# A change to a kernel

A Trainium2 kernel in Tile. Each change is traced through the code before it is run; then its result is given, and at the end why.

## The inputs

From the reference program:

~~~python
D_MODEL = 1024
BATCH = 1
SEQ = 256
DEPTH = 1
CHUNK = 64
N_MEM = 256
N_BRANCH = 4
MIX_W = D_MODEL // 2
CONV_WIDTH = 31
GLA_H = 4
GLA_DK = MIX_W // (2 * GLA_H)
GLA_DV = MIX_W // GLA_H
GLA_LOWRANK = 16
GLA_TAU = 16.0
SB_DH = 64
SB_H = MIX_W // SB_DH
SB_BLOCK = 128
LRU_BLOCKS = 8
LRU_BW = MIX_W // LRU_BLOCKS
LRU_CONV = 4
LRU_C = 8.0
MEM_H = 4
MEM_DH = D_MODEL // MEM_H
N_EXPERTS = 32
TOP_K = 4
MOE_FF = D_MODEL
SWIGLU_LIMIT = 7.0
SWIGLU_ALPHA = 1.702
MOE_BLOCK = 128
LN_EPS = 1e-5
DEEPNORM_ALPHA = (2 * DEPTH) ** 0.25
DEEPNORM_BETA = (8 * DEPTH) ** -0.25
IN_SIZES = (MIX_W, MIX_W,
            GLA_H * GLA_DK, GLA_H * GLA_DK, GLA_H * GLA_DV, GLA_H * GLA_DV, GLA_LOWRANK,
            SB_H * SB_DH, SB_H * SB_DH, SB_H * SB_DH,
            MIX_W, MIX_W,
            N_BRANCH * D_MODEL)
IN_COLS = sum(IN_SIZES)
SPLIT_POINTS = tuple(int(v) for v in np.cumsum(IN_SIZES)[:-1])
kernel_name = "hybrid_streaming_encoder_deepnorm_moe"
~~~

The reference program's inputs, by name, type and shape:

~~~text
x: float32 [1, 256, 1024]
mem: float32 [1, 256, 1024]
ln0_g: float32 [1024]
ln0_b: float32 [1024]
w_in: float32 [1, 1024, 9232]
b_in: float32 [1, 9232]
conv_a_w: float32 [1, 31, 512]
conv_a_b: float32 [1, 512]
ln_a_g: float32 [1, 512]
ln_a_b: float32 [1, 512]
gla_wa2: float32 [1, 16, 256]
gla_ba: float32 [1, 256]
gla_norm_g: float32 [1, 128]
conv_d_w: float32 [1, 4, 512]
conv_d_b: float32 [1, 512]
lru_wa: float32 [1, 8, 64, 64]
lru_ba: float32 [1, 512]
lru_wx: float32 [1, 8, 64, 64]
lru_bx: float32 [1, 512]
lru_lambda: float32 [1, 512]
w_branch: float32 [1, 4, 512, 1024]
w_out: float32 [1, 1024, 1024]
b_out: float32 [1, 1024]
ln1_g: float32 [1, 1024]
ln1_b: float32 [1, 1024]
ca_wq: float32 [1, 1024, 1024]
ca_wk: float32 [1, 1024, 1024]
ca_wv: float32 [1, 1024, 1024]
ca_wo: float32 [1, 1024, 1024]
ln2_g: float32 [1, 1024]
ln2_b: float32 [1, 1024]
router_w: float32 [1, 1024, 32]
router_b: float32 [1, 32]
moe_w1: float32 [1, 32, 1024, 2048]
moe_b1: float32 [1, 32, 2048]
moe_w2: float32 [1, 32, 1024, 1024]
moe_b2: float32 [1, 32, 1024]
ln3_g: float32 [1, 1024]
ln3_b: float32 [1, 1024]
~~~

## The kernel

This version passes the check below. Parts that the changes do not touch are left out, as marked.

~~~python
from contextlib import ExitStack
import concourse.bass as bass
import concourse.tile as tile
from concourse import mybir
from concourse._compat import with_exitstack
F32 = mybir.dt.float32
F32R = mybir.dt.float32r
BF16 = mybir.dt.bfloat16
I32 = mybir.dt.int32
AF = mybir.ActivationFunctionType
ALU = mybir.AluOpType
AX = mybir.AxisListType
ET = mybir.EngineType
PSUM = bass.MemoryType.PSUM
P = 128
D = 1024
T = 256
NT = 2
KD = 8
NE = 32
# ... lines 21 to 27 left out
ALPHA = 2.0 ** 0.25
# ... lines 29 to 34 left out
for _name, _w in (("b0", 20), ("b1", 52), ("blr", 1), ("ln0g", 8), ("ln0b", 8), ("caw", 124), ("cab", 4),
# ... lines 36 to 41 left out
def hybrid_layer_kernel(ctx: ExitStack, tc: tile.TileContext, t, dbg=None):
    nc = tc.nc
    V, A, G, PE, S = nc.vector, nc.scalar, nc.gpsimd, nc.tensor, nc.sync
    ctx.enter_context(tc.manual_schedule())
    def dump(name, ap):
        if dbg and name in dbg:
            S.dma_start(dbg[name], ap)
    xrow = t["x"].rearrange("b (n p) d -> p (b n) d", p=P)
    cp = ctx.enter_context(tc.tile_pool(name="consts", bufs=1))
    slots = {}
    def open_ring(names, **kw):
        pool = ctx.enter_context(tc.tile_pool(name="ring_" + names[0], bufs=1, reuse_waits="tile", **kw))
        slots.update((n, pool) for n in names)
    def slot(where, shape, name, dt=F32):
        return slots[where].tile(shape, dt, tag=where, name=name)
    def hi_lo(where, name, n=2 * D):
        w = slot(where, [P, 2, n], name, F32R)
        return w[:, 0, :], w[:, 1, :]
    def by_k(pair):
        return tuple(a.rearrange("p (k t) -> p k t", k=KD) for a in pair)
    open_ring(["m", "raw0", "raw1", "W0", "W1", "W2"])
    pre = ctx.enter_context(ExitStack())
    pmm = pre.enter_context(tc.tile_pool(name="pmm", bufs=2, space=PSUM, reuse_waits="tile"))
    pax = pre.enter_context(tc.tile_pool(name="pax", bufs=2, space=PSUM, reuse_waits="tile"))
    pzs = ExitStack()
    pz = pzs.enter_context(tc.tile_pool(name="pz", bufs=4, space=PSUM, side="right", reuse_waits="tile"))
# ... lines 68 to 77 stand in the diff
        return cols[:rows, o:o + 1]
    def bias_col(c):
        return col("b0", c // P) if c < 2560 else col("b1", (c - 2576) // P)
    ident = cp.tile([P, P], F32, name="ident")
    G.memset(ident, 0.0)
    G.affine_select(out=ident, in_=ident, compare_op=ALU.not_equal, fill=1.0, base=0, pattern=[[-1, P]],
                    channel_multiplier=1)
    eps = cp.tile([P, 1], F32, name="eps")
    G.memset(eps, EPS)
    def aggr(pool, st, tag):
        mv = pool.tile([P, 2], F32, tag=tag + "mv", name=tag + "mv", bufs=2)
        V.bn_aggr(mv, st)
        rstd = pool.tile([P, 1], F32, tag=tag + "rs", name=tag + "rs", bufs=2)
        A.activation(rstd, mv[:, 1:2], AF.Sqrt, bias=eps)
        return mv[:, 0:1], rstd
    def norm(x, mean, rstd):
        V.reciprocal(rstd, rstd)
        V.tensor_scalar(x, x, mean, rstd, ALU.subtract, ALU.mult)
    def split(src, hi, lo):
        A.copy(hi, src)
        V.tensor_tensor(lo, src, hi.bitcast(F32), ALU.subtract)
    def mm3(out, wa, xa, ks, first=True, last=True):
        (wh, wl), (xh, xl) = wa, xa
        for i in ks:
            PE.matmul(out, wh(i), xh(i), start=first and i == ks[0], stop=False)
        for i in ks:
            PE.matmul(out, wh(i), xl(i), start=False, stop=False)
        for i in ks:
            PE.matmul(out, wl(i), xh(i), start=False, stop=last and i == ks[-1])
    class Unit:
        def __init__(self, src, k, c, run):
            self.src, self.k, self.c, self.run = src, k, c, run
            self.i = len(queue)
        def load(self):
            where = "m" if self.i == 2 else f"raw{(self.i - (self.i > 2)) % 2}"
            self.raw = slot(where, [P, self.k * self.c], "w_f")
            S.dma_start(self.raw, self.src)
        def split(self):
            hi, lo = hi_lo(f"W{self.i % 3}", "w_hl")
            n = self.k * self.c * POOL_PART // 16
# ... lines 118 to 124 stand in the diff
                G.tensor_tensor(lo[:, :n], self.raw[:, :n], hi.bitcast(F32)[:, :n], ALU.subtract)
            if n < self.k * self.c:
                V.tensor_tensor(lo[:, n:], self.raw[:, n:], hi.bitcast(F32)[:, n:], ALU.subtract)
            self.w = tuple(a.rearrange("p (k c) -> p k c", k=self.k) for a in (hi, lo))
    queue = []
    chains, conv, heavy = [], [None], []
    def advance():
        for c in sorted(chains, key=lambda c: c is conv[0]):
            if c is conv[0] and heavy:
                heavy.pop()
                continue
            try:
                next(c)
            except StopIteration:
                chains.remove(c)
    def finish(c):
        while c in chains:
            advance()
    st_ = {"load": 0, "split": 0, "done": 0}
    def prime(nl, ns):
        while st_["load"] < min(nl, len(queue)):
            queue[st_["load"]].load()
            st_["load"] += 1
        while st_["split"] < min(ns, len(queue)):
            queue[st_["split"]].split()
            st_["split"] += 1
    def step(n=1):
        for _ in range(n):
            i = st_["done"]
            prime(i + 3, i + 2)
            advance()
            prime(i + 4, i + 3)
            r = queue[i].run(queue[i].w)
            next(r)
            advance()
            for _ in r:
                pass
            st_["done"] += 1
    def cm(ps, j, w, x, k, off=0):
        sl = slice(off + j * P, off + (j + 1) * P)
        mm3(ps[:, j, :], (lambda i: w[0][:, i, sl], lambda i: w[1][:, i, sl]),
            (lambda i: x[0][:, i, :], lambda i: x[1][:, i, :]), range(k))
    def tm(ps, n, w, x, k):
        sl = slice(n * P, (n + 1) * P)
        mm3(ps[:, n, :], (lambda i: x[0][:, i, sl], lambda i: x[1][:, i, sl]),
            (lambda i: w[0][:, i, :], lambda i: w[1][:, i, :]), range(k))
    pms, pmi = [(pz, "z")], [0]
    def psum():
        pool, tag = pms[pmi[0] % len(pms)]
        pmi[0] += 1
        return pool.tile([P, 2, T], F32, tag=tag, name="ps_mm")
    def to_cm(xn, n, dst, g, b, alloc=None):
        for q in range(2):
            ps = alloc() if alloc else pax.tile([P, 4, P], F32, tag="ax", name="ps_tr")
            for j in range(4):
                k = 4 * q + j
                PE.transpose(ps[:, j, :], xn[:, k * P:(k + 1) * P], ident)
            for j in range(4):
                k = 4 * q + j
                o = dst[:, k, n * P:(n + 1) * P]
                if q:
                    V.tensor_scalar(o, ps[:, j, :], col(g, k), col(b, k), ALU.mult, ALU.add)
                else:
                    A.activation(o, ps[:, j, :], AF.Identity, bias=col(b, k), scale=col(g, k))
# ... lines 189 to 192 left out
    def unit_in(q, f, token_major=False):
        def run(w):
            ps = psum()
            for j in range(2):
                (tm if token_major else cm)(ps, j, w, hx, KD)
                if j == 0:
                    yield
            f(ps)
        queue.append(Unit(wi[q], KD, 256, run))
# ... lines 202 to 204 left out
    held = {}
# ... lines 206 to 209 left out
    def eva_g(q):
        def f(ps):
            sg = ttile(ap, 512, "a_sg").rearrange("p (b t) -> p b t", b=2)
            for j in range(2):
                c = 2 * q + j
                A.activation(sg[:, j, :], ps[:, j, :], AF.Sigmoid, bias=bias_col(512 + c * P))
                V.scalar_tensor_tensor(u[:, c, 30:286], held["v", q][:, j, :], bias_col(c * P), sg[:, j, :], ALU.add, ALU.mult)
        return f
    def ttile(pool, n, tag, bufs=None, dt=F32):
        return pool.tile([P, n], dt, tag=tag, name=tag, bufs=bufs)
    def b4(a):
# ... lines 221 to 236 stand in the diff
            V.bn_stats(sts[n][:, j, :], xt[n][:, j * 512:(j + 1) * 512])
        mr0.append(aggr(cp, sts[n], "l0"))
# ... lines 239 to 253 stand in the diff
    G.memset(ones, 1.0 / 512.0)
    nones = bp.tile([P, P], F32, name="nones")
    G.memset(nones, -1.0)
    ntri = bp.tile([P, P], F32, name="ntri")
    G.affine_select(out=ntri, in_=nones, compare_op=ALU.is_ge, fill=0.0, base=0, pattern=[[-1, P]],
                    channel_multiplier=1)
    identb = bp.tile([P, P], BF16, name="identb")
    G.tensor_copy(identb, ident)
    zmask = bp.tile([P, 3, P], BF16, name="zmask")
    G.memset(zmask, 0.0)
    for j in (0, 2):
        G.affine_select(out=zmask[:, j, :], in_=zmask[:, j, :], compare_op=ALU.is_gt, fill=NEG, base=0,
                        pattern=[[1, P]], channel_multiplier=-1)
    cmaskf = bp.tile([P, P], F32, name="cmaskf")
    G.memset(cmaskf, 1.0)
    G.affine_select(out=cmaskf, in_=cmaskf, compare_op=ALU.is_ge, fill=0.0, base=0, pattern=[[1, P]],
                    channel_multiplier=-1)
# ... lines 271 to 281 left out
    def small_loads():
        S.dma_start(wlr, t["w_lr"])
        S.dma_start(wa2, t["gla_wa2"])
        S.dma_start(bb[:, 0, :], t["b_in"][0:1, 1536:2048].to_broadcast([P, 512]))
        S.dma_start(bb[:, 1, :], t["b_in"][0:1, 3600:4112].to_broadcast([P, 512]))
        for m in range(2):
            for par in range(2):
                S.dma_start(lru[par * 64:(par + 1) * 64, m], t[("lru_wa", "lru_wx")[m]].rearrange("(j q) c d -> q c j d", q=2)[par])
    ap = br.enter_context(tc.tile_pool(name="br_a", bufs=1))
# ... lines 291 to 293 left out
    def ysplit(n, src):
        yh[n] = ap.tile([P, 4, T], F32R, tag="yhi", bufs=2, name=f"yh{n}")
        yl[n] = ap.tile([P, 4, T], F32R, tag="ylo", bufs=2, name=f"yl{n}")
        split(src, yh[n], yl[n])
# ... lines 298 to 310 left out
    def chain_a():
# ... lines 312 to 315 left out
        V.tensor_tensor(ca, ca, ps_m[:, None, :].to_broadcast([P, 4, T]), ALU.subtract)
# ... lines 317 to 326 left out
        V.tensor_tensor(ca, ca, rs[:, None, :].to_broadcast([P, 4, T]), ALU.mult)
# ... lines 328 to 331 left out
        A.activation(sq, ca, AF.Sigmoid)
# ... lines 333 to 337 left out
    xc_ = br.enter_context(ExitStack())
    tcp = xc_.enter_context(tc.tile_pool(name="br_c", bufs=1, reuse_waits="tile"))
# ... lines 340 to 351 left out
    def ec_v(q):
        def f(ps):
            V.tensor_tensor(vc[:, :, q * 256:(q + 1) * 256], ps,
                            bb[:, 1:2, q * 256:(q + 1) * 256].to_broadcast([P, 2, 256]), ALU.add)
        return f
    zm = zmask.rearrange("p a b -> p (a b)")
    def chain_c():
        yh[2] = ap.tile([P, 4, T], F32R, tag="yhi", bufs=2, name="yh2")
        yl[2] = ap.tile([P, 4, T], F32R, tag="ylo", bufs=2, name="yl2")
        prev = None
        for hp in range(5):
            args, sps = [], []
            if hp < 4:
                for par in range(2):
                    rows = slice(par * 64, par * 64 + 64)
                    arg = pz.tile([P, 384], F32, tag="z", name="ps_z")
                    PE.matmul(arg[:, 0:256], kc[rows, hp, 0:P], qc[rows, hp, :], start=True, stop=False, skip_group_check=True)
                    PE.matmul(arg[:, 256:384], kc[rows, hp, P:T], qc[rows, hp, P:T], start=False, stop=False, skip_group_check=True)
                    args.append(arg)
                for arg in args:
# ... lines 372 to 374 left out
                    sps.append(ab)
            yield
            ws = []
            if prev is not None:
                for arg in prev:
                    w = ttile(tcp, 384, "c_w", 2)
                    A.activation(w, arg, AF.Exp)
                    ws.append(w)
# ... lines 383 to 387 left out
            for arg, ab in zip(args, sps):
# ... lines 389 to 392 left out
            for arg, ab in zip(args, sps):
                PE.matmul(arg, ntri, ab, start=False, stop=False, skip_group_check=True)
                PE.matmul(arg[:, P:T], nones, ab[:, 256:384], start=False, stop=True, skip_group_check=True)
            if prev is not None:
# ... lines 397 to 402 left out
                split(ps, yh[2][:, hp - 1, :], yl[2][:, hp - 1, :])
            prev = args
            yield
    xs = ctx.enter_context(ExitStack())
    tb = xs.enter_context(tc.tile_pool(name="br_b", bufs=1, side="right", reuse_waits="tile"))
# ... lines 408 to 411 left out
    def chain_b0():
        split(wlr, wlr_hi, wlr_lo)
# ... lines 414 to 426 left out
        for j in range(2):
            sl = slice(j * T, (j + 1) * T)
            V.tensor_scalar(e1[:, sl], ps_x[:, j, :], col("gba", j), 0.0, ALU.add, ALU.min)
            A.activation(e2[:, sl], ps_x[:, j, :], AF.Abs, bias=col("gba", j))
        A.activation(e2, e2, AF.Exp, scale=-1.0)
        A.activation(e2, e2, AF.Ln, bias=1.0)
        yield
        yield
        V.tensor_tensor(e1, e1, e2, ALU.subtract)
        V.tensor_tensor_scan(b16, rst, e1, 0.0, ALU.mult, ALU.add)
        b3 = b16.rearrange("p (c s) -> p c s", s=64)
        V.tensor_tensor(e3.rearrange("p (c s) -> p c s", s=64), b3[:, :, 63:64].to_broadcast([P, 8, 64]), b3, ALU.subtract)
        A.activation(e1, b16, AF.Exp, scale=1.0 / 16.0)
        A.activation(e2, b16, AF.Exp, scale=-1.0 / 16.0)
        A.activation(e3, e3, AF.Exp, scale=1.0 / 16.0)
    def eb_q(ps):
        for j in range(2):
            V.scalar_tensor_tensor(qd[:, j, :], ps[:, j, :], bias_col(1024 + j * P), e1[:, j * T:(j + 1) * T], ALU.add, ALU.mult)
        chains.append(chain_b())
# ... lines 446 to 449 left out
    def eb_v(q):
        def f(ps):
            V.tensor_tensor(vb[:, :, q * 256:(q + 1) * 256], ps,
                            bb[:, 0:1, q * 256:(q + 1) * 256].to_broadcast([P, 2, 256]), ALU.add)
        return f
    def eb_r(q):
        def f(ps):
            for j in range(2):
                c = 2 * q + j
                A.activation(sil[:, c, :], ps[:, j, :], AF.Sigmoid, bias=bias_col(2048 + c * P))
# ... lines 460 to 464 left out
    def chain_b():
# ... lines 466 to 469 left out
        for par in range(2):
            ps = pax.tile([P, 4, P], F32, tag="ax", name="ps_st")
            rows = slice(par * 64, (par + 1) * 64)
            for n in range(NT):
                for j in range(2):
                    tk = slice(n * P, (n + 1) * P)
# ... lines 476 to 482 left out
        ps = pax.tile([P, 4, P], F32, tag="ax", name="ps_ke")
# ... lines 484 to 486 left out
        A.copy(ket, ps.rearrange("p (n j) c -> p n j c", n=NT))
# ... lines 488 to 491 left out
        for c in range(3):
            ps = pax.tile([P, 2, P], F32, tag="ax", name="ps_kv")
            n, rows = c // 2, slice((c % 2) * 64, (c % 2) * 64 + 64)
# ... lines 495 to 505 left out
        for n in range(NT):
            for par in range(2):
                hr = slice(par * 64, par * 64 + 64)
# ... lines 509 to 518 left out
                A.copy(ob[:, n].rearrange("p (j q) v -> p q j v", q=2)[:, par], ps)
# ... lines 520 to 533 left out
        G.tensor_tensor(obf, obf, ms[:, :, None].to_broadcast([P, 8, P]), ALU.mult)
# ... lines 535 to 537 left out
        while not sil_ready:
            yield
        yb = b4(ttile(tb, 4 * T, "st"))
        for n in range(NT):
            ps = psum().rearrange("p a (b c) -> p (a b) c", c=P)
# ... lines 543 to 549 left out
    td = xs.enter_context(tc.tile_pool(name="br_d", bufs=1, side="right", reuse_waits="tile"))
# ... lines 551 to 559 left out
    def ed_g(q):
        def f(ps):
            for j in range(2):
                A.activation(gl[:, 2 * q + j, :], ps[:, j, :], AF.Gelu_apprx_tanh, bias=bias_col(4624 + q * 256 + j * P))
            if q == 1:
                gl_ready.append(1)
        return f
    gl_ready = []
    def chain_d():
# ... lines 569 to 578 left out
        A.activation(l_e, l_e, AF.Exp, scale=-1.0)
# ... lines 580 to 592 left out
        while len(chains_c_done) < 2:
            yield
            yield
        t2 = xd2.enter_context(tc.tile_pool(name="br_d2", bufs=1, reuse_waits="tile"))
        dr, di, th = (b4(ttile(t2, 4 * T, n)) for n in ("d_r", "d_i", "d_th"))
        ri = (dr, di)
        for m in range(2):
            for q in range(2):
                ps = psum()
                for j in range(2):
                    c = 2 * q + j
                    for par in range(2):
                        rows = slice(par * 64, (par + 1) * 64)
                        PE.matmul(ps[rows, j, :], lru[rows, m, c, :], xc[rows, c, :], start=True, stop=True,
                                  skip_group_check=True)
                for j in range(2):
                    c = 2 * q + j
                    A.activation(ri[m][:, c, :], ps[:, j, :], AF.Sigmoid, bias=col(("lba", "lbx")[m], c))
# ... lines 611 to 621 left out
        heavy.append(1)
        V.scalar_tensor_tensor(th, di, 1.0, th, ALU.add, ALU.mult)
        A.activation(th, th, AF.Sqrt, scale=-1.0)
# ... lines 625 to 627 left out
        heavy.append(1)
# ... lines 629 to 633 left out
        while not gl_ready:
            yield
            yield
        heavy.append(1)
# ... lines 638 to 641 left out
        heavy.append(1)
        ysplit(3, th)
    def unit_gate(n, q):
        def run(w):
            ps = psum()
            cm(ps, 0, w, hx, KD)
            yield
            cm(ps, 1, w, hx, KD)
            g = ap.tile([P, 2, T], F32, tag="gate", name="gate", bufs=4)
            gates[n, q] = g
            for j in range(2):
                A.activation(g[:, j, :], ps[:, j, :], AF.Sigmoid, bias=bias_col(5136 + n * D + q * 256 + j * P))
        queue.append(Unit(wi[20 + 4 * n + q], KD, 256, run))
    def unit_wb(n, hf, first):
        def run(w):
            for qq in range(2):
                ps = psum()
                for j in range(2):
                    cm(ps, j, w, (yh[n], yl[n]), 4, off=256 * qq)
                if qq == 0:
                    yield
                q = 2 * hf + qq
                g = gates[n, q]
                m = merged[:, 2 * q:2 * q + 2, :]
                if first:
                    V.tensor_tensor(m, ps, g, ALU.mult)
                else:
                    V.tensor_tensor(g, ps, g, ALU.mult)
                    G.tensor_tensor(m, m, g, ALU.add)
        queue.append(Unit(t["w_branch"][2 * n + hf], 4, 512, run))
# ... lines 672 to 685 left out
        unit_in(18 + q, ed_g(q))
    for i, n in enumerate((2, 1, 3, 0)):
        if n == 0:
            for q in range(4):
                unit_gate(n, q)
            unit_wb(n, 0, False)
            unit_wb(n, 1, False)
        else:
            for hf in range(2):
# ... lines 695 to 719 stand in the diff
    pm4 = pm4s.enter_context(tc.tile_pool(name="pm4", bufs=4, space=PSUM, side="right", reuse_waits="tile"))
    pms[:] = [(pm4, "mm")] * 4 + [(pmm, "mm")] * 2
    xd2 = br.enter_context(ExitStack())
    chains_c_done += [1, 1]
    until(NMIX - 6)
    assert not chains, chains
    xd2.close()
    xs.close()
    open_ring(["X", "f", "h"], side="right")
# ... lines 729 to 759 stand in the diff
            cm(ps, 0, w, mx, KD)
            yield
            cm(ps, 1, w, mx, KD)
            A.copy(kT[:, 2 * q:2 * q + 2, :], ps)
        queue.append(Unit(t["ca_wk"][q], KD, 256, run))
    def unit_out(q):
        def run(w):
            sl = slice(q * 256, (q + 1) * 256)
            ps = psum()
            tm(ps, 0, w, merged_x, KD)
            yield
            tm(ps, 1, w, merged_x, KD)
            for n in range(NT):
                V.tensor_tensor(h[:, n, sl], h[:, n, sl], ps[:, n, :], ALU.add)
                V.bn_stats(st1[n][:, q, :], h[:, n, sl])
        queue.append(Unit(t["w_out"][q], KD, 256, run))
    def unit_q(q):
        def run(w):
            ps = psum()
            cm(ps, 0, w, h1x, KD)
            yield
            cm(ps, 1, w, h1x, KD)
# ... lines 782 to 796 stand in the diff
            (lambda i: w[0][:, i, :], lambda i: w[1][:, i, :]), ks, first, last)
    def eva_o(q, n, ps):
        sl = slice(q * 256, (q + 1) * 256)
        V.scalar_tensor_tensor(h[:, n, sl], h[:, n, sl], ALPHA, ps, ALU.mult, ALU.add)
# ... lines 801 to 820 stand in the diff
                half(pss[0][0], 0, w2[0], range(8), True, True)
                eva_o(2, 0, pss[0][0])
                h_in(0, 0, 4)
                half(pss[1][0], 0, w2[1], range(8), True, True)
                eva_o(3, 0, pss[1][0])
                ln2_stats(0)
                yield
                h_in(1, 0, 4)
                half(pss[0][1], 1, w2[0], range(8), True, True)
                eva_o(2, 1, pss[0][1])
                h_in(0, 4, 8)
                half(pss[1][1], 1, w2[1], range(4), True, False)
                logits(0, 0, 8)
                logits(1, 0, 4)
                h_in(1, 4, 6)
                half(pss[1][1], 1, w2[1], range(4, 8), False, True)
                ln2_norm(0)
                choice[0] = choose(0)
                eva_o(3, 1, pss[1][1])
                h_in(1, 6, 8)
                ln2_stats(1)
                place(0)
                logits(1, 4, 6)
                logits(1, 6, 8)
            else:
                yield
        queue.append(Unit(t["ca_wo"][q], KD, 256, run))
    unit_k(0)
    for q in range(4):
        unit_out(q)
    for q in range(1, 4):
        unit_k(q)
# ... lines 853 to 863 stand in the diff
    br.close()
    open_ring(["k", "v", "A", "E", "b"])
    rt = ctx.enter_context(tc.tile_pool(name="routing", bufs=1, reuse_waits="tile"))
    merged_x = by_k(hi_lo("A", "merged_hl"))
    for q in range(4):
        sl = slice(2 * q, 2 * q + 2)
# ... lines 870 to 875 stand in the diff
    def next_slot(is_small):
        names = small_ if is_small else big
        taken[is_small] += 1
        return names[(taken[is_small] - 1) % len(names)]
    free_ranks = {c: [r for r in range(NE) if CAPS[r] == c] for c in set(CAPS)}
    groups = []
    for kind in GROUPS:
        groups.append([(free_ranks[c].pop(0), c) for c in KINDS[kind]])
    assert not any(free_ranks.values()), free_ranks
    units = [u for g in groups for u in g]
    def tiles(which, i):
        return [(which, units[i][0], k) for k in range(KD // 2)]
# ... lines 888 to 894 left out
    w1, w2, index, gb3 = [[] for _ in range(NE)], [[] for _ in range(NE)], {}, []
    loaded = [0]
    def expert_rows(name, r, rows, e=None):
# ... lines 898 to 903 left out
        return t[name][bass.ds(e, 1), rows, :].rearrange("o p c -> (o p) c")
    def load_experts(n):
        while loaded[0] < min(n, len(stream)):
            which, r, k = stream[loaded[0]]
            loaded[0] += 1
            where = next_slot(which == 1)
            rows = slice(k * 256, (k + 1) * 256)
            if which == 0:
                w = slot(where, [P, 2, 2 * D], "w1")
                S.dma_start(w, expert_rows("moe_w1", r, rows).rearrange("(p j) c -> p j c", j=2))
                w1[r].append(w)
            elif which == 2:
                w = slot(where, [P, 2, 2 * D], "gb3")
                for j in range(2):
                    S.dma_start(w[:, j, :D], t["ln3_" + "gb"[j]].rearrange("(o d) -> o d", o=1).to_broadcast([P, D]))
                gb3.append(w)
            else:
                w = slot(where, [P, 2, D], "w2")
                S.dma_start(w, expert_rows("moe_w2", r, rows).rearrange("(p j) c -> p j c", j=2))
                w2[r].append(w)
    def pairs(ws):
        return lambda k: ws[k // 2][:, k % 2, :]
    def feature_tile(f0, k):
        f = f0 + k // 2 * 256 + k % 2
        return slice(f, f + 255, 2)
    rwf, rwg = (p3.tile([P, KD, NE], F32, name=n) for n in ("rw", "rwg"))
    rb = p3.tile([P, NE], F32, name="rb")
    rsum = p3.tile([NE, 2], F32, name="rsum")
    rgb = p3.tile([P, 2, NE], F32, name="rgb")
    gb2 = slot("b", [P, 2, D], "gb2")
    gb2p = rt.tile([P, 2, KD // 2, 2], F32, name="gb2p")
    b1f = slot("E", [96, 2 * D], "b1f")
    tri = p3.tile([P, P], BF16, name="tri")
    onesb = p3.tile([P, P], BF16, name="onesb")
    ones32 = p3.tile([P, NE], F32, name="ones32")
    iota = rt.tile([P, T + FB], F32, name="iota")
    aident = rt.tile([P, P], F32, name="aident")
    b12 = rt.tile([P, 2 * D], BF16, name="b12")
# ... lines 942 to 944 left out
    tie = p3.tile([P, NE + 1], F32, name="tie")
    ecol = p3.tile([P, 2], BF16, name="ecol")
    caps = p3.tile([1, NE], F32, name="caps")
    def chain_const():
        S.dma_start(rwf, t["router_w"])
        S.dma_start(rb, t["router_b"].rearrange("(o d) -> o d", o=1).to_broadcast([P, NE]))
        for j in range(2):
            S.dma_start(gb2[:, j, :], t["ln2_" + "gb"[j]].rearrange("(o d) -> o d", o=1).to_broadcast([P, D]))
            S.dma_start(gb2p[:, j], t["ln2_" + "gb"[j]].rearrange("(k p j) -> p k j", p=P, j=2))
        o = _COLS["ln2g"]
        G.tensor_tensor(rwg, rwf, cols[:, o:o + KD, None].to_broadcast([P, KD, NE]), ALU.mult)
        G.memset(tri, 1.0)
        G.affine_select(out=tri, in_=tri, compare_op=ALU.is_gt, fill=0.0, base=0, pattern=[[1, P]], channel_multiplier=-1)
        G.memset(onesb, 1.0)
        G.memset(ones32, 1.0)
        G.iota(iota, pattern=[[1, T + FB]], base=-int(BIG), channel_multiplier=0, allow_small_or_imprecise_dtypes=True)
        G.memset(aident, 0.0)
        G.affine_select(out=aident, in_=aident, compare_op=ALU.not_equal, fill=ALPHA, base=0, pattern=[[-1, P]],
# ... lines 963 to 966 left out
        for j in range(4):
            rows = slice(32 * j, 32 * j + 32)
# ... lines 969 to 981 left out
        for j in range(3):
            S.dma_start(b1f[32 * j:32 * j + 32, :], t["moe_b1"])
        yield
        yield
        ps = pax.tile([NE, 2], F32, tag="ax", name="ps_rs")
# ... lines 987 to 989 left out
        for rows in (96, 64, 32):
            for q in range(2):
                yield
                sl = slice(q * D, (q + 1) * D)
                A.copy(b1s[:rows, sl], b1f[:rows, sl])
                if rows > 32:
                    V.tensor_tensor(b1f[:rows - 32, sl], b1f[:rows - 32, sl], b1s[:rows - 32, sl], ALU.subtract)
        S.dma_start(b2, t["moe_b2"])
        ps = pax.tile([P, 2, NE], F32, tag="ax", name="ps_rgb")
        for j in range(2):
            PE.matmul(ps[:, j, :], rsum[:, j:j + 1].to_broadcast([NE, P]), ident[:NE, :NE], start=True, stop=True)
        V.tensor_scalar(rgb[:, 0, :], ps[:, 0, :], -1.0, None, ALU.mult)
        V.tensor_tensor(rgb[:, 1, :], ps[:, 1, :], rb, ALU.add)
    chains.append(chain_const())
    step(5)
    h1x = by_k(hi_lo("A", "h1T_hl"))
    hf = slot("f", [P, KD, T], "h1T_f")
    g1, b1 = bcast("ln1_g"), bcast("ln1_b")
    def chain_ln1():
        mr = [aggr(p3, st1[n], "l1") for n in range(NT)]
# ... lines 1010 to 1012 left out
        to_cm(h[:, 0, :], 0, hf, "ln1g", "ln1b")
        yield
        to_cm(h[:, 1, :], 1, hf, "ln1g", "ln1b")
        for q in range(2):
            sl = slice(4 * q, 4 * q + 4)
            split(hf[:, sl, :], h1x[0][:, sl, :], h1x[1][:, sl, :])
        for n in range(NT):
            G.tensor_tensor(h[:, n, :], h[:, n, :], g1, ALU.mult)
            G.tensor_tensor(h[:, n, :], h[:, n, :], b1, ALU.add)
            dump(f"h1_{n}", h[:, n, :])
# ... lines 1023 to 1029 stand in the diff
        pr = p3.tile([P, NT, T], F32, tag="pr", name="pr", bufs=4)
        ps = pax.tile([P, NT, T], F32, tag="ax", name="ps_sc")
        for n in range(NT):
            for j in range(2):
                PE.matmul(ps[:, n, :], qT[:, 2 * hd + j, n * P:(n + 1) * P], kT[:, 2 * hd + j, :], start=j == 0, stop=j == 1)
        mx_ = p3.tile([P, NT], F32, tag="mx", name="mx", bufs=2)
        sm = p3.tile([P, NT], F32, tag="sm", name="sm", bufs=2)
        V.tensor_reduce(mx_, ps, AX.X, ALU.max, negate=True)
        for n in range(NT):
# ... lines 1039 to 1046 stand in the diff
            for m in range(2):
                PE.transpose(ps[:, m, n * P:(n + 1) * P], pr[:, n, m * P:(m + 1) * P], ident)
        V.tensor_copy(pt, ps)
        yield
        if not oT:
            oT.extend(by_k(hi_lo("A", "oT_hl")))
        ps = pax.tile([P, 2, T], F32, tag="ax", name="ps_ov")
        for j in range(2):
            for m in range(2):
# ... lines 1056 to 1065 stand in the diff
    mr2, choice, ps_lg = {}, {}, {}
    def ln2_stats(n):
        mv = p3.tile([P, 2], F32, tag="l2mv", name="l2mv", bufs=2)
        V.bn_aggr(mv, st2[n])
        rstd = p3.tile([P, 1], F32, tag="l2rs", name="l2rs", bufs=2)
        A.activation(rstd, mv[:, 1:2], AF.Sqrt, bias=eps)
        mr2[n] = (mv[:, 0:1], rstd)
    def ln2_norm(n):
        mean, rstd = mr2[n]
        nmr = p3.tile([P, 1], F32, tag="l2nm", name="l2nm", bufs=2)
# ... lines 1076 to 1078 left out
    def h_in(n, k0, k1):
        ps = psum().rearrange("p a (b c) -> p (a b) c", c=P)
        for k in range(k0, k1):
            PE.transpose(ps[:, k - k0, :], h[:, n, k * P:(k + 1) * P], ident)
        A.copy(h2T[0][:, k0:k1, n * P:(n + 1) * P], ps[:, :k1 - k0, :])
# ... lines 1084 to 1090 left out
    mskb4 = p3.tile([P, NT, 4 * NE], BF16, name="mskb")
# ... lines 1092 to 1096 left out
    def r(nm, w=NE):
        return p3.tile([P, w], F32, tag="r_" + nm, name="r_" + nm, bufs=2)
# ... lines 1099 to 1115 left out
        A.activation(ex, lg, AF.Exp, bias=ng)
        return ex
    def place(n):
        ps = pax.tile([P, NE], F32, tag="ax", name="ps_pos")
# ... lines 1120 to 1128 left out
    step(2)
    assert not chains, chains
    h2T[0] = slot("v", [P, KD, T], "h2T")
    A.activation(scr, eps, AF.Sqrt)
    load_experts(8)
    step(2)
    pm4s.close()
    pacc = ctx.enter_context(tc.tile_pool(name="pacc", bufs=1, space=PSUM, side="right", reuse_waits="tile"))
# ... lines 1137 to 1140 left out
    def onehot(sg, key, group):
        for n in range(NT):
            c0 = 0
            for cap in sorted({c for _, c in group}, reverse=True):
                rs = [r for r, c in group if c == cap]
                w = len(rs) * cap
                V.tensor_tensor(sg[:, n, c0:c0 + w].rearrange("p (e s) -> p e s", s=cap),
                                iota[:, None, :cap].to_broadcast([P, len(rs), cap]),
                                key[:, n, rs[0]:rs[-1] + 1, None].to_broadcast([P, len(rs), cap]), ALU.is_equal)
# ... lines 1150 to 1152 left out
    def gather_mm(pss, sg, w, ns=range(NT)):
        for k, n in [(k, n) for k in range(KD) for n in ns]:
            PE.matmul(pss[k // 4][:, k % 4 * w:(k % 4 + 1) * w], h[:, n, feature_tile(0, k)], sg[:, n, :w],
                      start=n == 0 and k % 4 == 0, stop=n == NT - 1, skip_group_check=True)
    def gather_out(pss, xg, w):
        for i in range(2):
            (V.tensor_copy if i else A.copy)(xg[:, 4 * i:4 * i + 4, :w], pss[i][:, :4 * w].rearrange("p (k s) -> p k s", k=4))
    sg0 = rt.tile([P, NT, P], F32, tag="sg2", name="sg2")
    def onehot0(n):
        V.tensor_tensor(sg0[:, n, :].rearrange("p (e s) -> p e s", s=FB), iota[:, None, :FB].to_broadcast([P, 2, FB]),
                          key[:, n, AHEAD[0]:AHEAD[1] + 1:AHEAD[1] - AHEAD[0], None].to_broadcast([P, 2, FB]), ALU.is_equal)
# ... lines 1164 to 1166 left out
    A.activation(scr, eps, AF.Exp)
    gather_mm(acc[1], sg0, P, [0])
    for n in range(NT):
        if n:
            place(n)
        G.tensor_copy(mskb4[:, n, NE:].rearrange("p (j e) -> p j e", j=3), mskb[:, n, None, :].to_broadcast([P, 3, NE]))
    onehot0(1)
    ex0, ex1 = [exps(n, *choice[n]) for n in range(NT)]
    krow = p3.tile([P, NE + 1], F32, name="krow")
    rank = p3.tile([P, 1], F32, name="rank")
    ps = pax.tile([P, NE + 1], F32, tag="ax", name="ps_cnt")
# ... lines 1178 to 1186 left out
    ps = pax.tile([P, 2 * NE], F32, tag="ax", name="ps_ord")
# ... lines 1188 to 1190 left out
    load_experts(12)
    dump("order", order)
    over = p3.tile([1, NE], F32, name="over")
    novr = p3.tile([1, 1], F32, name="novr")
# ... lines 1195 to 1199 left out
    A.activation(scr, eps, AF.Sigmoid)
# ... lines 1201 to 1206 left out
    open_ring(["n"], side="right")
    mp = ctx.enter_context(tc.tile_pool(name="moe", bufs=1, side="right", reuse_waits="tile"))
    xg = mp.tile([P, KD, P], F32, name="xg")
    ph = ctx.enter_context(tc.tile_pool(name="ph", bufs=1, space=PSUM, reuse_waits="tile"))
    py = ctx.enter_context(tc.tile_pool(name="py", bufs=2, space=PSUM, reuse_waits="tile"))
    def one_bank(shape, name):
        return py.tile(shape, F32, tag="y", name=name)
    def two_banks(name):
        ps = ph.tile([P, 2, 512], F32, tag="h", name=name)
        return [ps[:, i, :] for i in range(2)]
    for k in range(KD):
        o, ps = xg[:, k, :], acc[1][k // 4][:, k % 4 * P:(k % 4 + 1) * P]
# ... lines 1219 to 1226 left out
        ps = one_bank([P, 2 * T], "ps_kgT")[96:]
# ... lines 1228 to 1232 left out
        ps = one_bank([P, 2, NT, NE], "ps_kg")
# ... lines 1234 to 1244 left out
    def up(r, cap, x, weight, hp_=None):
        if hp_ is None:
            hp_ = [one_bank([P, 512], "ps_h") for _ in range(2)] if cap == 128 else []
            hp_ += two_banks("ps_h")
        mi = [(m, i) for m in range(2) for i in range(2)]
        for m, i in mi:
            c = (2 * m + i) * 512
            PE.matmul(up_out(cap, hp_, m, i), sel[:96, r:r + 1].to_broadcast([96, cap]), b1s[:, c:c + 512],
# ... lines 1253 to 1260 left out
    def swiglu(cap, hp_, act):
        for i in range(2 if cap == 128 else 1):
            rows = slice(0, 128 if cap > 32 else 64)
# ... lines 1264 to 1266 left out
            A.activation(sg, g, AF.Sigmoid, scale=GATE_ALPHA)
# ... lines 1268 to 1286 left out
        return mp.tile([P, KD * (P if tag == "at" else FB)], F32, tag=tag, name=tag)[:, :KD * cap].rearrange("p (k s) -> p k s", k=KD)
    def scatter(r, cap, off, tag):
        m = 1 if cap == 128 else 2
        sg = mp.tile([P, NT, P], F32, tag="sc", name="sc")[:, :, :m * cap]
        for n in range(NT):
            V.tensor_scalar(sg[:, n].rearrange("p (a s) -> p a s", a=m), iota[:, None, off:off + cap].to_broadcast([P, m, cap]),
                            key[:, n, r:r + 1], gate[:, n, r:r + 1], ALU.is_equal, ALU.mult)
        ps = one_bank([P, NT, P], "ps_sc")[:m * cap]
# ... lines 1295 to 1297 left out
        A.copy(o, ps)
        return o
    def down(cap, at, weight, tag="y"):
        ps = [one_bank([P, 512], "ps_y") for _ in range(2 if cap == 128 else 1)]
        for k in range(KD):
            w = weight(k)
            for q in range(2):
                if cap == 128:
                    o = ps[q]
                elif cap == 64:
# ... lines 1308 to 1312 left out
        y = mp.tile([P, D if tag == "y" else 512], F32, tag=tag, name=tag)
        if cap == 128:
            A.copy(y[:, :512], ps[0])
            V.tensor_copy(y[:, 512:], ps[1])
        elif cap == 64:
            A.copy(y[:, :512], ps[0])
        else:
            A.copy(y[:64, :512], ps[0][:64, :])
            V.tensor_tensor(y[:64, :512], y[:64, :512], ps[0][64:, :], ALU.add)
        return y
    def combine(cap, y, sc, last=False):
        for n in range(NT):
            for q in range(2):
                if cap == 128:
                    a, b = sc[:, n, :], y[:, q * 512:(q + 1) * 512]
                else:
                    rows = slice(q * cap, q * cap + cap)
                    a, b = sc[rows, n, :], y[rows, :512]
                PE.matmul(acc[n][q], a, b, start=False, stop=last, skip_group_check=True)
    act0 = mp.tile([P, D], F32, name="act0")
    def more_tokens():
        some = [ET.PE, ET.Activation, ET.DVE, ET.SP]
        n_over = nc.values_load(order[0:1, 2 * NE:], engines=some, min_val=0, max_val=NE)
        with tc.If(n_over > 0, preferred_fallthrough_block=False):
            for r in range(NE):
                n_r = nc.values_load(order[0:1, NE + r:NE + r + 1], engines=some, min_val=0, max_val=T)
                with tc.If(n_r > CAPS[r], preferred_fallthrough_block=False):
                    e = nc.values_load(order[0:1, r:r + 1], engines=[ET.Activation], min_val=0, max_val=NE - 1) if r else None
                    def weights(name, c):
                        loads = {}
                        def weight(k):
                            if k // 2 not in loads:
                                w = loads[k // 2] = slot(spare, [P, 2, 2 * D], "w")
                                rows = expert_rows(name, r, slice(k // 2 * 256, k // 2 * 256 + 256), e)
# ... lines 1347 to 1349 left out
                    for off in range(CAPS[r], T, FB):
                        sg = mp.tile([P, NT, P], F32, tag="sc", name="sg1")
                        for n in range(NT):
                            V.tensor_tensor(sg[:, n, :FB], iota[:, off:off + FB], key[:, n, r:r + 1].to_broadcast([P, FB]),
                                            ALU.is_equal)
                        pss = two_banks("ps_g")
                        gather_mm(pss, sg, FB)
                        xo = at_tile(FB, "ao")
                        gather_out(pss, xo, FB)
                        ho = up(r, FB, xo, weights("moe_w1", 2 * D), [one_bank([P, 512], "ps_ho") for _ in range(2)])
# ... lines 1360 to 1363 left out
                        combine(FB, down(FB, at, weights("moe_w2", D), "yo"), so)
    eps3 = mp.tile([P, 1], F32, name="eps3")
    firsts, place_in = {}, {}
    for gi, g in enumerate(groups):
        c0 = 0
        for r, c in g:
            place_in[r] = slice(c0, c0 + c)
# ... lines 1371 to 1373 left out
    for i in range(NE):
# ... lines 1375 to 1406 left out
        if nxt:
            pss = two_banks("ps_g")
# ... lines 1409 to 1411 left out
        at = transpose_act(cap, act0, at_tile(cap, "at"))
# ... lines 1413 to 1422 left out
    def sl(q):
# ... lines 1424 to 1507 left out
~~~

## The check

Each version is built for the chip and then run in the instruction-level simulator with its race detector on. The run must end, and the outputs must be finite and agree with the reference within bounds. A version can fail by a data race, a semaphore race, a deadlock, NaN or inf, wrong values, a read of memory that it has not written, or a refusal by the build. The simulator fills memory that was never written with NaN and refuses most reads of bytes that still belong to an earlier tile. Tile gives a tile its slot at its first write; tiles of one tag take their slots in the order in which the code first writes them, while other ready work may be reordered; a deadlock over slots is found when the kernel is built. The race detector takes semaphore waits and drains, with what follows from them, as order. Queue order serves between TensorE's matmuls and transposes, except in the row-tile case below; on another engine it does not order a compute instruction's write after an earlier compute instruction's read, whatever the distance. It also counts as data races, when nothing orders them, two engines on one PSUM bank and 32-partition quadrant, reads included; two matmuls from different row tiles of one tiling mode into one bank and quadrant; and two Pool instructions in which different Q7 cores both read or both write the same 16 partitions, the cores being counted from each operand's start partition. A wait on an engine's compute instruction covers its earlier compute instructions. Most reads of SBUF or PSUM bytes last written under another tensor's name are refused, padding included.

## Change 1, to the kernel above

~~~diff
--- before.py
+++ after.py
@@ -68,10 +68,15 @@
     br = pre.enter_context(ExitStack())
     bp = br.enter_context(tc.tile_pool(name="branch", bufs=1))
     xs = ctx.enter_context(ExitStack())
-    xp = xs.enter_context(tc.tile_pool(name="xp", bufs=1, side="right"))
+    xp = xs.enter_context(tc.tile_pool(name="xp", bufs=1, side="right", reuse_waits="tile"))
+    dp = ctx.enter_context(tc.tile_pool(name="scratch", bufs=1, space=bass.MemoryType.DRAM))
+    s_mem = dp.tile([P, 2, KD * T], F32, name="s_mem")
+    s_v = dp.tile([P, NT, D], F32, name="s_v")
+    s_h = dp.tile([P, NT, D], F32, name="s_h")
+    mf = xp.tile([P, KD, T], F32, name="memT_f")
+    for i in range(2):
+        S.dma_start(mf[:, 4 * i:4 * i + 4, :], t["memT"][:, 4 * i:4 * i + 4, :])
     xt = [xp.tile([P, D], F32, tag="xt", bufs=2, name=f"xt{i}") for i in range(NT)]
-    for i in range(NT):
-        S.dma_start(xt[i], xrow[:, i, :])
     cols = cp.tile([P, NCOL], F32, name="cols")
     def col(name, j=0, rows=P):
         o = _COLS[name] + j
@@ -118,7 +123,6 @@
             if self.i == 0:
                 A.copy(hi[:, :D], self.raw[:, :D])
                 V.tensor_copy(hi[:, D:], self.raw[:, D:])
-                n = 2 * D
             else:
                 A.copy(hi, self.raw)
             if n:
@@ -221,16 +225,41 @@
         return a.rearrange("p (b t) -> p b t", b=4)
     def b2_(a):
         return a.rearrange("p (b t) -> p b t", b=2)
+    mhl = xp.tile([P, 2, KD * T], F32R, name="memT_hl")
+    mx = mTh, mTl = by_k((mhl[:, 0, :], mhl[:, 1, :]))
+    def unit_v(q):
+        def run(w):
+            ps = psum()
+            tm(ps, 0, w, mx, KD)
+            yield
+            tm(ps, 1, w, mx, KD)
+            vs = xp.tile([P, 2, T], F32, tag="vs", name="vs", bufs=2)
+            A.copy(vs, ps)
+            S.dma_start(s_v[:, :, q * 256:(q + 1) * 256], vs)
+        queue.append(Unit(t["ca_wv"][q], KD, 256, run))
     hTf = xp.tile([P, KD, T], F32, name="hT_f")
     sts = [xp.tile([P, 2, 6], F32, name=f"st0{n}") for n in range(NT)]
+    for q in range(4):
+        unit_v(q)
     for q in range(2):
         unit_in(q, eva_v(q))
         unit_in(2 + q, eva_g(q))
     prime(1, 0)
+    for i in range(NT):
+        S.dma_start(xt[i], xrow[:, i, :])
     S.dma_start(cols, t["cols"])
-    prime(2, 0)
+    prime(3, 0)
+    row0 = [xp.tile([P, D], F32, name="bc_" + n) for n in ("ln0_g", "ln0_b", "b_out")]
+    for o, n in zip(row0, ("ln0_g", "ln0_b", "b_out")):
+        S.dma_start(o, t[n].rearrange("(o d) -> o d", o=1).to_broadcast([P, D]))
     warm = xp.tile([P, 1], F32, name="warm")
     A.activation(warm, eps, AF.Sqrt)
+    for q in range(4):
+        sl = slice(2 * q, 2 * q + 2)
+        split(mf[:, sl, :], mTh[:, sl, :], mTl[:, sl, :])
+    prime(3, 1)
+    S.dma_start(s_mem, mhl.bitcast(F32))
+    step(1)
     mr0 = []
     for n in range(NT):
         for j in range(2):
@@ -239,15 +268,23 @@
         if n == 1:
             norm(xt[0], *mr0[0])
     norm(xt[1], *mr0[1])
-    prime(2, 1)
+    step(1)
+    A.activation(warm, eps, AF.Sigmoid)
     to_cm(xt[0], 0, hTf, "ln0g", "ln0b")
-    to_cm(xt[1], 1, hTf, "ln0g", "ln0b", lambda: pz.tile([P, 4, P], F32, tag="z", name="ps_tr"))
+    to_cm(xt[1], 1, hTf, "ln0g", "ln0b", lambda: psum().rearrange("p a (b c) -> p (a b) c", c=P))
+    for n in range(NT):
+        G.tensor_tensor(xt[n], xt[n], row0[0], ALU.mult)
+    step(1)
     for q in range(2):
         (V.tensor_copy if q else A.copy)(hTh[:, 4 * q:4 * q + 4, :], hTf[:, 4 * q:4 * q + 4, :])
     for q in range(2):
         sl = slice(4 * q, 4 * q + 4)
         V.tensor_tensor(hT[:, sl, :], hTf[:, sl, :], hTh[:, sl, :].bitcast(F32), ALU.subtract)
-    A.activation(warm, eps, AF.Sigmoid)
+    for n in range(NT):
+        G.tensor_tensor(xt[n], xt[n], row0[1], ALU.add)
+        V.scalar_tensor_tensor(xt[n], xt[n], ALPHA, row0[2], ALU.mult, ALU.add)
+        S.dma_start(s_h[:, n, :], xt[n])
+    step(1)
     xs.close()
     bb = bp.tile([P, 2, 512], F32, name="bb")
     ones = bp.tile([P, P], F32, name="ones")
@@ -695,25 +732,25 @@
                 unit_gate(n, 2 * hf)
                 unit_gate(n, 2 * hf + 1)
                 unit_wb(n, hf, i == 0)
-    NMIX = len(queue)
+    NMIX, NV = len(queue), st_["done"]
     def until(n):
         step(n - st_["done"])
     step(1)
     small_loads()
     step(1)
     chains.append(chain_b0())
-    until(4)
+    until(NV + 4)
     pms[:] = [(pmm, "mm")]
     conv[0] = chain_conv()
     chains.append(conv[0])
-    until(7)
+    until(NV + 7)
     chains.append(chain_c())
-    until(16)
+    until(NV + 16)
     chains.append(chain_d())
-    until(18)
+    until(NV + 18)
     sil_ready.append(1)
     merged = slot("m", [P, KD, T], "merged")
-    until(20)
+    until(NV + 20)
     xc_.close()
     pzs.close()
     pm4s = ExitStack()
@@ -729,31 +766,15 @@
     small = ExitStack()
     p3 = small.enter_context(tc.tile_pool(name="p3", bufs=1, side="right", reuse_waits="tile"))
     def bcast(name):
-        o = p3.tile([P, D], F32, tag="bcast", name="bc_" + name, bufs=4)
+        o = p3.tile([P, D], F32, tag="bcast", name="bc_" + name, bufs=2)
         S.dma_start(o, t[name].rearrange("(o d) -> o d", o=1).to_broadcast([P, D]))
         return o
-    mf = slot("f", [P, KD, T], "memT_f")
-    mx = mTh, mTl = by_k(hi_lo("X", "memT_hl"))
+    mhl = slot("X", [P, 2, KD * T], "memT_hl", F32R)
+    mx = by_k((mhl[:, 0, :], mhl[:, 1, :]))
     h = slot("h", [P, NT, D], "h")
+    S.dma_start(h, s_h)
+    S.dma_start(mhl.bitcast(F32), s_mem)
     st1 = [p3.tile([P, 4, 6], F32, tag="st", bufs=4, name=f"st1{n}") for n in range(NT)]
-    def chain_mem():
-        S.dma_start(mf, t["memT"])
-        S.dma_start(h, xrow)
-        g0, b0, bo = bcast("ln0_g"), bcast("ln0_b"), bcast("b_out")
-        for q in range(4):
-            yield
-            yield
-            sl = slice(2 * q, 2 * q + 2)
-            split(mf[:, sl, :], mTh[:, sl, :], mTl[:, sl, :])
-            if q < 2:
-                V.tensor_scalar(h[:, q, :], h[:, q, :], *mr0[q], ALU.subtract, ALU.mult)
-                G.tensor_tensor(h[:, q, :], h[:, q, :], g0, ALU.mult)
-            else:
-                G.tensor_tensor(h[:, q - 2, :], h[:, q - 2, :], b0, ALU.add)
-        yield
-        for n in range(NT):
-            yield
-            V.scalar_tensor_tensor(h[:, n, :], h[:, n, :], ALPHA, bo, ALU.mult, ALU.add)
     def unit_k(q):
         def run(w):
             ps = psum()
@@ -782,15 +803,6 @@
             A.activation(qT[:, 2 * q:2 * q + 2, :], ps, AF.Copy, scale=0.0625)
             chains.append(chain_att(q))
         queue.append(Unit(t["ca_wq"][q], KD, 256, run))
-    def unit_v(q):
-        def run(w):
-            ps = psum()
-            tm(ps, 0, w, mx, KD)
-            yield
-            tm(ps, 1, w, mx, KD)
-            V.tensor_copy(vm[:, :, q * 256:(q + 1) * 256], ps)
-            v_done.append(q)
-        queue.append(Unit(t["ca_wv"][q], KD, 256, run))
     def half(ps, n, w, ks, first, last):
         sl = slice(n * P, (n + 1) * P)
         mm3(ps, (lambda i: oT[0][:, i, sl], lambda i: oT[1][:, i, sl]),
@@ -801,20 +813,24 @@
         V.bn_stats(st2[n][:, q, :], h[:, n, sl])
     def unit_o(q):
         def run(w):
-            ps = [psum()[:, 0, :] for _ in range(NT)]
+            ps = [psum()[:, 0, :] for _ in range(NT)] if q % 2 == 0 else None
             if q == 0:
-                half(ps[0], 0, w, range(6), True, False)
+                w2 = (w, queue[st_["done"] + 1].w)
+                pss = (ps, [psum()[:, 0, :] for _ in range(NT)])
+                parts = [(i, n) for i in range(2) for n in range(NT)]
+                def part(ks, which):
+                    for i, n in which:
+                        half(pss[i][n], n, w2[i], ks, ks[0] == 0, ks[-1] == KD - 1)
+                        if ks[-1] == KD - 1:
+                            eva_o(i, n, pss[i][n])
+                part(range(4), parts[:1])
                 yield
-                half(ps[1], 1, w, range(6), True, False)
-                for n in range(NT):
-                    half(ps[n], n, w, range(6, 8), False, True)
-                    eva_o(q, n, ps[n])
-            elif q == 1:
-                for n in range(NT):
-                    half(ps[n], n, w, range(8), True, True)
-                    eva_o(q, n, ps[n])
-                    if n == 0:
-                        yield
+                part(range(4), parts[1:])
+                advance()
+                part(range(4, 6), parts[:2])
+                advance()
+                part(range(4, 6), parts[2:])
+                part(range(6, 8), parts)
             elif q == 2:
                 w2 = (w, queue[st_["done"] + 1].w)
                 pss = (ps, [psum()[:, 0, :] for _ in range(NT)])
@@ -853,11 +869,8 @@
     for q in range(4):
         unit_q(q)
     for q in range(4):
-        unit_v(q)
-    for q in range(4):
         unit_o(q)
     chains.append(chain_a())
-    chains.append(chain_mem())
     until(NMIX)
     assert not chains, chains
     dump("merged", merged)
@@ -870,6 +883,7 @@
         split(merged[:, sl, :], merged_x[0][:, sl, :], merged_x[1][:, sl, :])
     kT = slot("k", [P, KD, T], "kT")
     vm = slot("v", [P, NT, D], "vm")
+    S.dma_start(vm, s_v)
     big = ["E", "X", "W1", "W2", "W0", "A"]
     small_ = ["f", "k", "m", "raw0", "raw1", "v", "n", "b"]
     taken = [0, 0]
@@ -1023,7 +1037,6 @@
     chains.append(chain_ln1())
     step(3)
     qT = slot("m", [P, KD, T], "qT")
-    v_done = []
     oT = []
     def chain_att(hd):
         yield
@@ -1039,8 +1052,7 @@
             A.activation(pr[:, n, :], ps[:, n, :], AF.Exp, bias=mx_[:, n:n + 1], accum_out=sm[:, n:n + 1])
         V.reciprocal(sm, sm)
         V.tensor_tensor(pr, pr, sm[:, :, None].to_broadcast([P, NT, T]), ALU.mult)
-        while hd not in v_done:
-            yield
+        yield
         pt = p3.tile([P, 2, T], F32, tag="pt", name="pt", bufs=2)
         ps = pax.tile([P, 2, T], F32, tag="ax", name="ps_pt")
         for n in range(NT):
@@ -1056,10 +1068,8 @@
                 PE.matmul(ps[:, j, :], vm[:, m, (2 * hd + j) * P:(2 * hd + j + 1) * P], pt[:, m, :], start=m == 0, stop=m == 1)
         sl = slice(2 * hd, 2 * hd + 2)
         split(ps, oT[0][:, sl, :], oT[1][:, sl, :])
+    load_experts(3)
     step(4)
-    load_experts(2)
-    step(4)
-    load_experts(3)
     st2 = [p3.tile([P, 4, 6], F32, tag="st", bufs=4, name=f"st2{n}") for n in range(NT)]
     scr = p3.tile([P, 1], F32, name="scr")
     h2T = [None]
~~~

### Trace

1. The diff hunk by hunk.
   - `xp` gains `reuse_waits="tile"`. A DRAM pool gives `s_mem`, `s_v` and `s_h`. `mf` moves into `xp`, and the `xt` loads move later.
   - `Unit.split` drops `n = 2 * D` for unit 0.
   - New `mhl`, `mx`, `unit_v` (psum tag "z", `vs`, `s_v`) and `row0`. Four `step(1)` calls run before `xs.close()`, and `s_h` is written.
   - The `until` marks shift by `NV`.
   - `bcast` has 2 bufs. "X" and `h` are reloaded from DRAM, and `chain_mem` is gone.
   - The late `unit_v` is gone. `unit_o(0)` and `unit_o(1)` are merged, with inner `advance()` calls.
   - `vm` comes from `s_v`. `chain_att` swaps `while hd not in v_done: yield` for one `yield`.
   - `load_experts(3)` moves ahead of the q units, and one `step(4)` goes.

2. Early ring. Units 0..3 are v0..v3, and loads go to raw0, raw1, m, raw0.
   - By the end of the step with done=0, units up to 3 are loaded and 0..2 are split into W0, W1, W2. Unit 3's load into raw0 follows split 0.
   - The step with done=1 splits unit 3 into W0, after run(0) was emitted.
   - The step with done=3 loads unit 6 into raw1 after split 4.
   - In `Unit.split` without `n = 2 * D`, `if n < self.k * self.c` gives the remainder to V, so all 2048 columns of lo are written. The ring order holds.

3. Early data.
   - `mf` is loaded in halves 0:4 and 4:8, then split in four pairs into all 8 k of `mhl`. `s_mem` gets [P,2,2048] after that.
   - `vs` [P,2,256] goes to `s_v[:, :, q*256:...]`, and four of these cover 1024 columns.
   - `hTh` is filled after the third step. Unit 4, the first reader of `hx`, runs only after `xs.close()`.
   - All names the early steps need (`psum`, `tm`, `queue`, `chains`) exist by then. Rebinding `mx` later cannot reach v0..v3, which have finished.

4. Residual value. `xt` is normalised and transposed, multiplied by g0, then b0 is added, then `ALPHA` times it plus b_out. The removed chain computed the same on `h`. The transposes precede the multiply in the code and touch the same tile, so the WAR dependency is tracked. `s_h[:, n, :]` has the token layout of `xrow`.

5. Space in `xp`: mf 8, xt 8, mhl 16, hTf 8, vs 4 and row0 12 KiB, about 56 KiB. The first ring holds 72 KiB. The full sum needs left-out tiles, and nothing printed puts it near 208 KiB.

6. F32R data reloaded through an F32 view: `S.dma_start(mhl.bitcast(F32), s_mem)` moves the same bits without a cast, so SP may issue it. Whether the builder objects to such a producer is not something the Trainium skill says.

7. Unit positions after NMIX: k0, out0..3, k1..3, q0..3, o0..3, which is 16 units. The steps are 5+3+4+2+2 = 16. The `step(4)` after `load_experts(3)` is therefore q0..q3. "X" (`mhl`) was last read by k3, so an expert load there is in order. The stream's order is left out.

8. Does the merged `unit_o(0)` see finished heads? `chain_att` has three yields, so four `next` calls finish it. att(3) is appended at the end of q3. In o0 its calls come at the step's two advances and the two inner ones, so `part(range(6, 8), ...)` follows the fourth. att(2) finishes at o0's second advance, before `range(4, 6)`. As emission order this is consistent.

9. Which wait left with `v_done`? The old loop held every chain before its `pt` section until `unit_v(hd)` had run, hence after q3. Its fourth call contains
   `oT.extend(by_k(hi_lo("A", "oT_hl")))`, then `split(ps, oT[0]..., oT[1]...)`. Slot "A" has one buffer, and `h1x = by_k(hi_lo("A", "h1T_hl"))` sits in it. `unit_q` reads `h1x`: `cm(ps, 0, w, h1x, KD)`, yield, `cm(ps, 1, w, h1x, KD)`. Can oT now come before the last of these reads?

10. Run by hand.
    - att(0) is appended at the end of q0.
    - q1: the first advance is call 1. The second is call 2 (scores, softmax), which stops at the new yield.
    - q2: the first advance is call 3 (pt). After `cm(ps, 0, ...)`, the second advance is call 4, where oT takes "A" and ACT is given `A.copy(hi, src)` into it.
    - Only after this does the code emit q2's `cm(ps, 1, w, h1x, KD)` and both of q3's.

    oT's first write thus stands before three quarters' worth of h1x work: q2's second half and all of q3. Nothing else holds it back, since `vm` now comes by DMA.

11. Consequence. The slot is released only after all accessors of h1T_hl, q3's matmuls included, so ACT's copy into oT waits for them. Can q3's matmuls run meanwhile? Its weights were split by q2's second `prime`, so they are ready. In that same second advance, however, att(1) runs call 2 after att(0). Its `A.activation(pr[:, n, :], ..., AF.Exp, ...)` is behind the blocked copy on ACT. In q3's first advance att(1) runs call 3: `PE.transpose(ps[...], pr[...], ident)`, which needs that Exp and stands on PE before q3's `cm(ps, 0, w, h1x, KD)`. The cycle is ACT copy → q3 matmuls → PE transposes → ACT Exp → ACT copy. ACT is strict FIFO and PE's matmuls keep program order, so no engine breaks it. The kernel enters `tc.manual_schedule()`, which points to code order being kept.

12. Could it surface otherwise? If the slot were handed over without the wait, q2 and q3 would read bytes of another tile. Tile's release over all accessors speaks for a cycle instead. A hoist of q3's matmuls ahead of att(1)'s transposes would escape, and the manual schedule speaks against that.

13. Weighing. The early v units, the DRAM copies and the head order in o0 hold. Slot "A" is claimed by oT in q2 while h1x is still to be read, on every run. The forecast is a deadlock over that slot, most likely found at build.

Verdict before the run: it deadlocks (chance of passing: 5 in 100).

### Result

The version deadlocked.

~~~text
DeadlockException: Deadlock detected!
Tile w_f_4571 (needed by I-4572, InstDMACopy from kernel.py::119) is waiting for a slot of tag 'raw0' of pool 'ring_m' (bufs=1); all of that tag's slots are held by w_f_4395.
Tile oT_hl_4426 (needed by I-4432, InstTensorCopy from kernel.py::102) is waiting for a slot of tag 'A' of pool 'ring_k' (bufs=1); all of that tag's slots are held by h1T_hl_4026.
If the tiles on a line above must be live at the same time, raise bufs= for their tag or give some of them another tag.
  line 1514, in kernel: with tile.TileContext(nc) as tc:
~~~

## Trying a fix

Steps 9 to 11 found it: `oT_hl_4426`, needed by I-4432, waits for tag 'A', held by `h1T_hl_4026`. The raw0 line (`w_f_4571`, `w_f_4395`) likely follows, a weight split behind that copy. The repair must emit every `h1x` read before `oT` claims "A".

~~~diff
--- before.py
+++ after.py
@@ -1061,4 +1061,6 @@
         V.tensor_copy(pt, ps)
         yield
+        while st_["done"] < NMIX + 12:
+            yield
         if not oT:
             oT.extend(by_k(hi_lo("A", "oT_hl")))
~~~

Twelve units after `NMIX` end with q3, so heads 0 and 1 resume at o0's first advance, just before `part(range(4), ...)`. Head 2 ends at the second advance and head 3 at the fourth, as `unit_o(0)` needs. The two waiting heads fill both `pt` buffers, but head 0 frees one before head 2 asks. A race or value fault behind the deadlock, in the DRAM copies or the early expert loads, remains the risk. Chance of passing: 77 in 100.

The patched version passed the check.

The run confirms that claiming `oT` after q3 ends the deadlock and that the DRAM copies and early expert loads pass as a whole; the patched version was not run on a chip. It cures the fault. "The repair must emit every `h1x` read" first is too strict: a later read is safe where it does not depend on work behind the first write of `oT`, and a free slot for `oT` would also do. The gate moves the value matmuls of heads 0 and 1 from q2 and q3 to o0's first advance.

## Why change 1 failed

A one-buffer tag passes on only after all accessors of its holder, those emitted later included. The rule comes from Tile's slot handling. So the code must place the old tile's last reader where it does not depend on work behind the new tile's first write. Before the change `while hd not in v_done: yield` did this without naming slot "A": no chain went on to its `pt` section until q3 had been emitted.

On a chip. The build stops while the instructions are being ordered, so no program exists and nothing reaches a chip.

The trace in hindsight. The forecast was right. Steps 9 to 11 decided it.

Step 10 is false in "three quarters' worth of h1x work": q2's second half and q3's two are three of eight halves.

Step 11 is false in "Its weights were split by q2's second `prime`". With q2 at index i, q1's step calls `prime(i + 3, i + 2)` as its second prime, which already splits index i+1, q3. The weights are ready all the same.

The first result bears out step 12's preference: the wait was kept. The patched version keeps the F32R reload doubted in step 6, so that builds. It also keeps the tiles of step 5 and the `load_experts(3)` of step 7, so the space fits and the early expert loads do not block, which the printed lines alone left open.

To carry over. When a change removes a wait that held a generator chain back, count its `next` calls again and check, for any one-buffer slot that the chain claims, that no reader of the old tile depends on work behind the new tile's first write. Emitting the claim after the old tile's last reader is the simple way to ensure it.
